# A change to a kernel

A Trainium2 kernel in Tile for eight cores. Each change is traced through the code before it is run; then its result is given, and at the end why.

## The inputs

From the reference program:

~~~python
D_MODEL = 1024
BATCH = 1
SEQ = 512
DEPTH = 2
CHUNK = 64
Q_BLOCK = 128
EPS = 1e-6
D_PLE = 256
D_FF = 2816
A_HEADS = 8
A_KV_HEADS = 2
A_HEAD_DIM = 64
A_WINDOW = 128
A_WINDOW_CHUNKS = A_WINDOW // CHUNK
S5_CH = 256
S5_GROUP = 16
S5_GROUPS = S5_CH // S5_GROUP
S5_STATE = 64
C_HEADS = 8
C_HEAD_DIM = 64
C_Q_RANK = 256
C_KV_RANK = 128
IDX_HEADS = 4
IDX_DIM = 64
TOPK_MAX = 256
D_HEADS = 4
D_HEAD_DIM = 64
EV_WIDTHS = (A_HEADS * A_HEAD_DIM, A_KV_HEADS * A_HEAD_DIM, A_KV_HEADS * A_HEAD_DIM, S5_CH)
EV_IN = A_HEADS * A_HEAD_DIM + 2 * A_KV_HEADS * A_HEAD_DIM + S5_CH
EV_OUT = A_HEADS * A_HEAD_DIM + S5_CH
OD_WIDTHS = (C_Q_RANK, C_KV_RANK, IDX_DIM, IDX_HEADS,
             2 * D_HEADS * D_HEAD_DIM, 2 * D_HEADS * D_HEAD_DIM, 2 * D_HEADS * D_HEAD_DIM)
OD_IN = C_Q_RANK + C_KV_RANK + IDX_DIM + IDX_HEADS + 6 * D_HEADS * D_HEAD_DIM
OD_OUT = C_HEADS * C_HEAD_DIM + 2 * D_HEADS * D_HEAD_DIM
kernel_name = 'hybrid_streaming_encoder'
~~~

The reference program's inputs, by name, type and shape, before any split over the cores:

~~~text
x: bfloat16 [1, 512, 1024]
p: bfloat16 [2, 1, 512, 256]
norms: bfloat16 [2, 4, 1024]
ffn_w_gate: bfloat16 [2, 2, 1024, 2816]
ffn_w_up: bfloat16 [2, 2, 1024, 2816]
ffn_w_down: bfloat16 [2, 2, 2816, 1024]
ple_w_gate: bfloat16 [2, 1024, 1024]
ple_w_proj: bfloat16 [2, 256, 1024]
ev_w_in: bfloat16 [1, 1024, 1024]
ev_w_out: bfloat16 [1, 768, 1024]
a_sinks: bfloat16 [1, 8]
s5_lam_re: bfloat16 [1, 16, 64]
s5_lam_im: bfloat16 [1, 16, 64]
s5_log_dt: bfloat16 [1, 16]
s5_b_re: bfloat16 [1, 16, 64, 16]
s5_b_im: bfloat16 [1, 16, 64, 16]
s5_c_re: bfloat16 [1, 16, 16, 64]
s5_c_im: bfloat16 [1, 16, 16, 64]
s5_d: bfloat16 [1, 16, 16]
s5_w_glu: bfloat16 [1, 256, 256]
od_w_in: bfloat16 [1, 1024, 1988]
od_w_out: bfloat16 [1, 1024, 1024]
c_q_norm: bfloat16 [1, 256]
c_kv_norm: bfloat16 [1, 128]
c_w_uq: bfloat16 [1, 256, 512]
c_w_uk: bfloat16 [1, 128, 8, 64]
c_w_uv: bfloat16 [1, 128, 8, 64]
c_w_qidx: bfloat16 [1, 256, 256]
d_lam_q1: bfloat16 [1, 64]
d_lam_k1: bfloat16 [1, 64]
d_lam_q2: bfloat16 [1, 64]
d_lam_k2: bfloat16 [1, 64]
d_head_norm: bfloat16 [1, 128]
final_norm: bfloat16 [1024]
~~~

## The kernel

This version passes the check below. Parts that the changes do not touch are left out, as marked.

~~~python
import math
from concourse import mybir
import concourse.bass as bass
from concourse.masks import make_identity
from concourse.kernels.custom_comms.mesh import tile_mesh_allgather_device, tile_mesh_alltoall_device
RG = [list(range(8))]
ORD = {mybir.EngineType.PE, mybir.EngineType.DVE}
ALL = ("core_a", "core_b", "hbm")
BF = mybir.dt.bfloat16
F16 = mybir.dt.float16
F32 = mybir.dt.float32
I32 = mybir.dt.int32
AF = mybir.ActivationFunctionType
OP = mybir.AluOpType
AX = mybir.AxisListType
EPS = 1e-6
NEG = -1e30
LAM_INIT = 0.8 - 0.6 * math.exp(-0.3)
def input_shard_spec():
    return {
        "p": (None, None, ALL, None),
        "ffn_w_gate": (None, None, None, ALL),
        "ffn_w_up": (None, None, None, ALL),
        "ffn_w_down": (None, None, ALL, None),
    }
def kernel(tc, ins, outs):
    nc = tc.nc
    out = outs[0]
    V, S, G, T = nc.vector, nc.scalar, nc.gpsimd, nc.tensor
# ... lines 30 to 32 left out
    with es:
# ... lines 34 to 37 left out
        def PS(tag="ms"):
            return psp.tile([128, 512], F32, name="ps_" + tag, tag=tag, bufs={"gu": 4, "dn": 2, "ms": 2}[tag])
        def mm(o, l, r, start, stop):
            return T.matmul(o, l, r, start=start, stop=stop)
        def W(shape, dt=F32, name="w", bufs=1, tag=None):
            return work.tile(shape, dt, name=name, tag=tag or name, bufs=bufs)
        W0 = W
        def C(shape, dt=F32, name="c"):
            return cpool.tile(shape, dt, name=name)
# ... lines 47 to 49 left out
        DEPI = mybir.DependencyInfo(mybir.DependencyClass.Sync, mybir.DependencyReason.DATA)
        def load(dst, src, after=None):
            d = nc.sync.dma_start(out=dst, in_=src)
            if after is not None:
                tc.add_manual_dep(d.ins, after.ins.name, DEPI, reason="pace")
            return d
        def alloc_ffn():
            return (wpool.tile([128, 8, 352], BF, name="wg", bufs=2), wpool.tile([128, 8, 352], BF, name="wu", bufs=2),
                    wpool.tile([128, 3, 1024], BF, name="wd", bufs=2))
        def load_gu(n, w, after=None):
            i, s_ = n // 2, n % 2
            load(w[0][:], ins["ffn_w_gate"][i, s_].rearrange("(k p) f -> p k f", p=128), after)
            load(w[1][:], ins["ffn_w_up"][i, s_].rearrange("(k p) f -> p k f", p=128), after)
        def load_d(n, w, after=None):
            src = ins["ffn_w_down"][n // 2, n % 2]
            load(w[2][:, 0:2, :], src[0:256].rearrange("(k p) f -> p k f", p=128), after)
            load(w[2][0:96, 2, :], src[256:352], after)
        rowsA = W([9, 1024], BF, "rowsA", tag="t2b")
        S.dma_start(out=rowsA[0:8, :], in_=ins["norms"].rearrange("i n d -> (i n) d"))
        S.dma_start(out=rowsA[8:9, :], in_=ins["final_norm"][:].unsqueeze(0))
# ... lines 70 to 75 left out
        def WS(shape, dt=F32, name="w", bufs=1, tag=None):
            return sp_.tile(shape, dt, name=name, tag=tag or name, bufs=bufs)
        def lda(dst, src):
            nc.sync.dma_start(out=dst, in_=src)
# ... lines 80 to 96 left out
        early2 = wpool.tile([128, 8192], BF, name="early2", tag="win2")
        wplp = [early2[:, 2048 * i:2048 * i + 2048].rearrange("p (k f) -> p k f", k=2) for i in range(2)]
        early1 = wpool.tile([128, 4096], F32, name="early1", tag="wpl")
        wevin = wpool.tile([128, 8, 1028], BF, name="wevin", tag="win")
        wglu = C([128, 2, 256], BF, "wglu")
        wevout = wpool.tile([128, 6, 1024], BF, name="wevout", tag="wout")
# ... lines 103 to 116 left out
        def loads_b(after):
            evi = ins["ev_w_in"][0].rearrange("(k p) f -> p k f", p=128)
            for g2 in range(2):
                for m in range(4):
                    load(wevin[:, :, 128 * m + 64 * g2:128 * m + 64 * g2 + 64],
                         evi[:, :, 256 * g2 + 64 * m:256 * g2 + 64 * m + 64], after)
            load(wglu[:], ins["s5_w_glu"][0].rearrange("(k p) f -> p k f", p=128), after)
            wo = ins["ev_w_out"][0]
            for g2 in range(2):
                load(wevout[64 * g2:64 * g2 + 64, 0:4, :], wo[256 * g2:256 * g2 + 256].rearrange("(m d) f -> d m f", d=64), after)
            load(wevout[:, 4:6, :], wo[512:768].rearrange("(c p) f -> p c f", p=128), after)
# ... lines 128 to 133 left out
        idb = C([128, 128], BF, "idb")
# ... lines 135 to 156 left out
        def own_x():
            psx = PS()
            for k in range(8):
                mm(psx[:, 64 * k:64 * k + 64], xt[:, 128 * k:128 * k + 128], idb[0:64, 0:64], True, True)
            pv = psx[:].rearrange("p (k t) -> p k t", k=8)
            for hf in range(2):
                h[hf] = W([128, 8, 32], F32, "h%d" % hf, bufs=2)
                V.tensor_copy(h[hf][:], pv[:, :, 32 * hf:32 * hf + 32])
        ev0 = [W([128, 2, 8, 256], BF, "ev0_%d" % hf, tag="er%d" % hf) for hf in range(2)]
        idv = idb[:].rearrange("p (r q t) -> p r q t", r=2, q=2)
        def x_tr(ps, hf, k, b):
            mm(ps[:, 256 * (k % 2) + 64 * b:256 * (k % 2) + 64 * b + 64], xa[:, b, 128 * k:128 * k + 128], idv[:, :, hf, :], True, True)
        def x_split(ps, hf, k2, lo=True):
            for k in (2 * k2, 2 * k2 + 1):
                src = ps[:, 256 * (k % 2):256 * (k % 2) + 256]
                if hf == 0 and k2 % 2 == 1:
                    V.tensor_scalar(ev0[hf][:, 0, k, :], src, gT[:, k, 0:1], None, OP.mult)
                else:
                    S.activation(ev0[hf][:, 0, k, :], src, AF.Copy, scale=gT[:, k, 0:1])
            if lo:
                x_lo(ps, hf, k2)
        def x_lo(ps, hf, k2):
            for k in (2 * k2, 2 * k2 + 1):
                V.scalar_tensor_tensor(ev0[hf][:, 1, k, :], ps[:, 256 * (k % 2):256 * (k % 2) + 256], gT[:, k, 0:1], ev0[hf][:, 0, k, :], OP.mult, OP.subtract)
# ... lines 181 to 203 left out
        def x_front1(k2):
            ps = PS("ms")
            for k in (2 * k2, 2 * k2 + 1):
                for b in range(4):
                    x_tr(ps, 1, k, b)
            x_split(ps, 1, k2)
        def x_rstd():
            ps2 = PS("ms")
            mm(ps2[:], onesf[:], xd[:].rearrange("p b t -> p (b t)"), True, True)
            S.copy(rb[:].rearrange("p q (r t) -> p r q t", t=32), ps2[:].rearrange("p (r q t) -> p r q t", q=2, t=32))
        def rstd_a(lhs_list, n, T_, nm):
            ps = PS()
            for a, l in enumerate(lhs_list):
                mm(ps[0:T_, 0:1], l, invn[n], a == 0, a == len(lhs_list) - 1)
            v = W([128, 1], F32, "v" + nm, bufs=2)
            V.tensor_scalar(v[0:T_], ps[0:T_, 0:1], EPS, None, OP.add)
            r = W([128, 1], F32, "r" + nm, bufs=2)
            G.tensor_tensor(r[0:T_], v[0:T_], nhalf[0:T_], OP.pow)
            return r, r
        def rstd_b(d, T_):
            ps2 = PS()
            mm(ps2[:, 0:T_], d[0:T_, 0:1].broadcast_to([T_, 128]), idf[0:T_, 0:T_], True, True)
            return ps2[:, 0:T_]
        def rstd_bc(lhs_list, n, T_, nm):
            return rstd_b(rstd_a(lhs_list, n, T_, nm)[1], T_)
        def warm(n, tag="gu"):
            ps = PS(tag)
            for _ in range(n):
                mm(ps[:], idb[:], wz[:], True, True)
        def norm_a(hf, gi):
            ht = h[hf]
            sq = W([128, 8, 32], F32, "sq%d" % hf)
            S.activation(sq[:], ht[:], AF.Square)
            hg = W([128, 8, 32], F32, "hg%d" % hf)
            V.tensor_mul(hg[:], ht[:], gT[:, :, gi:gi + 1].broadcast_to([128, 8, 32]))
            r, d = rstd_a([sq[:, k, :] for k in range(8)], 1024, 32, "n%d" % hf)
            return hg, r, d
        def norm_b(hf, st, hi, lo=None, nw=0):
            hg, _, d = st
            r = rstd_b(d, 32)
            if nw:
                warm(nw)
            rbc = r.unsqueeze(1).broadcast_to([128, 8, 32])
            V.tensor_mul(hi, hg[:], rbc)
            if lo is not None:
                hn = W([128, 8, 32], F32, "hn%d" % hf)
                V.tensor_mul(hn[:], hg[:], rbc)
                V.tensor_sub(lo, hn[:], hi)
        def front_b(hf, st, nj):
            sn = W([128, nj, 8, 32], F16, "sn%d_%d" % (hf, nj), tag="sn%d" % hf)
            norm_b(hf, st, sn[:, 0], sn[:, 1] if nj == 2 else None)
            ev = W([128, nj, 8, 8, 32], F16, "ev%d_%d" % (hf, nj), tag="er%d" % hf)
            for j in range(nj):
                tile_mesh_allgather_device(tc, ev[:, j].rearrange("p r k t -> p r (k t)"), sn[:, j].rearrange("p k t -> p (k t)"),
                                           "R p f -> S p R f", replica_groups=RG, stream=("h%d", "g%d")[j] % hf)
            return lambda j, k: ev[:, j, :, k, :]
        def ffn_mid(hf, ev, w, nj, hooks, rb=None, fine=False):
            def at(k, *a):
                if k in hooks:
                    hooks[k](*a)
            wg, wu, wd = w
            ah = W([128, 3, 2, 256], F16, "ah%d" % hf)
            for m in range(3):
                M = 128 if m < 2 else 96
                psg, psu = PS("gu"), PS("gu")
                GU = [(psg, wg), (psu, wu)]
# ... lines 270 to 301 left out
            def down(ps, m2, ks):
                for mi in range(2):
                    m = 2 * m2 + mi
                    for k in ks:
                        M = 128 if k < 2 else 96
                        for j in range(nj):
                            mm(ps[:, 256 * mi:256 * mi + 256], wd[0:M, k, 128 * m:128 * m + 128], ah[0:M, k, j, :],
                               mi == 0 and k == 0 and j == 0, mi == 1 and k == 2 and j == nj - 1)
# ... lines 310 to 313 left out
            for m2 in range(4):
# ... lines 315 to 326 left out
                for i_, (a_, n_) in enumerate(pieces):
                    if a_ + n_ == 2 * m2 + 2:
                        tile_mesh_alltoall_device(tc, pv[i_], part[:, :, a_:a_ + n_, :].rearrange("p s m t -> p s (m t)"),
                                                  "R p S f -> S p R f", replica_groups=RG, stream=("h%d", "g%d", "i%d")[i_] % hf)
                at("d%d" % m2)
            return [(a_, n_, v_) for (a_, n_), v_ in zip(pieces, pv)]
# ... lines 333 to 348 left out
        def setup_b1():
            pT = WS([128, 2, 2, 64], BF, "pT")
            ps = PS()
            for i in range(2):
                for k in range(2):
                    mm(ps[:, 128 * i + 64 * k:128 * i + 64 * k + 64], pt[:, i, 128 * k:128 * k + 128], idb[0:64, 0:64], True, True)
            V.tensor_copy(pT[:].rearrange("p i k t -> p (i k t)"), ps[:, 0:256])
            c["pp"] = []
            for i in range(2):
# ... lines 358 to 362 left out
                S.activation(pp[:].rearrange("p k t -> p (k t)"), ps[:], AF.Copy, scale=0.5)
                c["pp"].append(pp)
            sinkT = C([128, 4], F32, "sinkT")
            V.tensor_scalar(sinkT[:], sinkb[:], -1.0, None, OP.mult)
# ... lines 367 to 384 left out
        def setup_a1():
# ... lines 386 to 393 left out
            G.memset(bigm[:, 0:512], 0.0)
            G.memset(bigm[:, 512:1024], NEG)
            pm8 = C([128, 8], F32, "pm8")
            V.memset(pm8[:], 0.0)
            V.memset(pm8[:, 0:1], NEG)
            pm = C([128, 1], F32, "pm")
            V.tensor_copy(pm[:], pm8[:, bass.ds(pid, 1)])
# ... lines 401 to 403 left out
            c["pmb"] = pmb
            vmb = C([128, 512], BF, "vmb")
            V.tensor_copy(vmb[:], bigm[:, bass.ds(448 - 64 * pid, 512)])
            sel2 = C([64, 128], F32, "sel2")
            V.tensor_copy(sel2[:, 0:64], idf[0:64, 0:64])
            V.tensor_copy(sel2[:, 64:128], idf[0:64, 0:64])
            c["vmb"], c["sel2"] = vmb, sel2
            vm2 = C([128, 256], F32, "vm2")
            perm = C([128, 128], F32, "perm")
            selm = C([128, 2, 128], BF, "selm")
            G.memset(selm[:], 0.0)
            for n in range(2):
# ... lines 416 to 418 left out
                for g in range(2):
                    G.tensor_scalar(selm[pr, n, 64 * g:64 * g + 64], idf[pr, pr], -NEG, 0.0, OP.mult, OP.add)
            c["vm2"], c["perm"], c["selm"] = vm2, perm, selm
            qz, qlz = C([128, 4, 192], F16, "qz"), C([64, 4, 192], F16, "qlz")
# ... lines 423 to 448 left out
        def setup_a2():
            lr, li, th, tf, mag, lrdt = [sv[k_] for k_ in ("lr", "li", "th", "tf", "mag", "lrdt")]
            NT = 71
# ... lines 452 to 454 left out
            MAGIC = 12582912.0
# ... lines 456 to 460 left out
            PI = 3.1415925
            V.tensor_scalar(ang[:], ang[:], PI, -PI, OP.min, OP.max)
            st = early1[:, 0:8 * NT].rearrange("p (j t) -> p j t", j=8)
            ct = early1[:, 8 * NT:16 * NT].rearrange("p (j t) -> p j t", j=8)
            V.tensor_scalar(nn[:], ang[:], math.pi / 2, -2 * math.pi, OP.is_gt, OP.mult)
            V.scalar_tensor_tensor(nn[:], ang[:], math.pi / 2, nn[:], OP.add, OP.add)
            V.tensor_scalar(nn[:], nn[:], PI, -PI, OP.min, OP.max)
            S.activation(st[:], ang[:], AF.Sin)
            S.activation(ct[:], nn[:], AF.Sin)
            c["st"], c["ct"] = st, ct
        def setup_a3():
            lr, li, mag, mp, st, ct = [sv[k_] for k_ in ("lr", "li", "mag", "mp")] + [c["st"], c["ct"]]
            pw = []
            for nm, tb in (("pwr", ct), ("pwi", st)):
# ... lines 475 to 478 left out
                V.tensor_copy(sl[:], full[:, :, bass.ds(7 - pid, 8)])
                pw.append(sl)
            c["pw"] = pw
            dec = early1[:, 1136:1648].rearrange("p (j t) -> p j t", j=8)
# ... lines 483 to 497 left out
            for nm, (a, b, op) in (("zr", (am1, ai, OP.add)), ("zi", (ai, am1, OP.subtract))):
# ... lines 499 to 502 left out
                V.tensor_mul(q[:], q[:], rden[:])
                z.append(q)
            c["z"] = z
        def setup_f(n_):
            z = c["z"]
            zr, zi = [q[:].unsqueeze(2).broadcast_to([128, 8, 64]) for q in z]
            ct, st = c["ct"][:, :, 0:64], c["st"][:, :, 0:64]
            ft = WS([128, 8, 64], F32, "ft_")
            c.setdefault("f", [])
            for n, (ta, tb, op) in list(enumerate([(ct, st, OP.add), (st, ct, OP.subtract)]))[n_:n_ + 1]:
                f = early1[:, 2832 + 512 * n:3344 + 512 * n].rearrange("p (j t) -> p j t", j=8)
                G.tensor_mul(ft[:], zi, tb)
                V.tensor_mul(f, zr, ta)
                V.tensor_tensor(f, f if n == 0 else ft[:], ft[:] if n == 0 else f, op)
                c["f"].append(f)
        def setup_b2p():
            sv["NB"], sv["NC"] = [], []
            for n in range(2):
                NB = WS([128, 1184], BF, "NB%d" % n)
                G.memset(NB[:], 0.0)
                for g2 in range(2):
                    for jj in range(2):
                        dst = NB[64 * g2:64 * g2 + 64, 512 * jj + 16 * g2:512 * jj + 16 * g2 + 640].rearrange("p (q s) -> p q s", s=160)[:, :, 0:16]
                        V.tensor_copy(dst, bnat[64 * g2:64 * g2 + 64, n, 4 * jj:4 * jj + 4, :])
                sv["NB"].append(NB)
            pi_ = WS([128, 1], I32, "pi_")
            G.iota(pi_[:], [[0, 1]], base=0, channel_multiplier=1)
# ... lines 530 to 533 left out
            for n in range(2):
                NC = WS([128, 2, 128], BF, "NC%d" % n)
                for hh in range(2):
                    if n == 0:
                        V.tensor_scalar(NC[:, :, 64 * hh:64 * hh + 64], cnat[:, n], par[:, hh:hh + 1], None, OP.mult)
                    else:
                        V.tensor_scalar(NC[:, :, 64 * hh:64 * hh + 64], cnat[:, n], par[:, hh:hh + 1], -1.0, OP.mult, OP.mult)
                sv["NC"].append(NC)
            c["BT"] = [early2[:, 4096 + 1024 * n:5120 + 1024 * n].rearrange("p (j s) -> p j s", j=8) for n in range(2)]
            c["CT"] = [early1[:, 1648 + 592 * n:2240 + 592 * n].bitcast(BF) for n in range(2)]
        def setup_bt(n):
            for jj in range(2):
                ps = PS()
                for q in range(4):
                    j = 4 * jj + q
                    mm(ps[:, 128 * q:128 * q + 128], sv["NB"][n][:, 128 * j:128 * j + 128], idb[:], True, True)
                S.copy(c["BT"][n][:, 4 * jj:4 * jj + 4, :].rearrange("p a b -> p (a b)"), ps[:])
        def setup_ct(n):
            CT = c["CT"][n]
            G.memset(CT[:], 0.0)
            ps = PS()
            for cc in range(2):
                mm(ps[:, 128 * cc:128 * cc + 128], sv["NC"][n][:, cc, :], idb[:], True, True)
            for cc in range(2):
                dst = CT[:, 512 * cc:512 * cc + 640].rearrange("p (q s) -> p q s", s=160)[:, :, 0:32]
                S.copy(dst, ps[:, 128 * cc:128 * cc + 128].rearrange("p (q s) -> p q s", s=32))
        def hilo(hi, lo, src):
            S.copy(hi, src)
            V.tensor_sub(lo, src, hi)
        def mixer0(c):
            with tc.sbuf_pool(name="mx0", bufs=1) as mp_:
                mixer0_(c, lambda shape, dt=F32, name="w", bufs=1, tag=None: mp_.tile(shape, dt, name=name, tag=tag or name, bufs=bufs))
        def mixer0_(c, W):
            with tc.manual_schedule(engines=ORD):
                mixer0_body(c, W, c["hnh"])
        def mixer0_body(c, W, hnh):
            KJ = [(k, j) for k in range(8) for j in range(2)]
            psu = PS("gu")
            for m in range(2):
                for n, (k, j) in enumerate(KJ):
                    mm(psu[:, 64 * m:64 * m + 64], wevin[:, k, 768 + 128 * m:896 + 128 * m], hnh[:, j, k, :], n == 0, n == 15)
            uT = W([128, 2, 64], F32, "uT")
            uh = W([128, 2, 2, 64], F16, "uh")
# ... lines 577 to 579 left out
            S.copy(uT[:], pu)
            psb = [PS("dn"), PS("dn")]
            for n in range(2):
                for j in range(8):
                    for i in range(2):
                        mm(psb[n][:, 64 * j:64 * j + 64], c["BT"][n][:, j, :], uh[:, i, j // 4, :], i == 0, i == 1)
            psk = PS("gu")
            for n, (k, j) in enumerate(KJ):
                mm(psk[:, 0:64], wevin[:, k, 512:640], hnh[:, j, k, :], n == 0, n == 15)
            for n, (k, j) in enumerate(KJ):
                mm(psk[0:64, 64:192], hnh[:, j, k, :], wevin[:, k, 640:768], n == 0, n == 15)
            kvp = W([128, 192], F32, "kvp")
            G.memset(kvp[64:128, 64:192], 0.0)
            S.copy(kvp[:, 0:64], psk[:, 0:64])
            S.copy(kvp[0:64, 64:192], psk[0:64, 64:192])
            kva = W0([128, 8, 192], F32, "kva", tag="part0")
            tile_mesh_allgather_device(tc, kva[:], kvp[:], "R p f -> S p R f", replica_groups=RG, stream="kv")
            psq = PS("gu")
            for m in range(4):
                for n, (k, j) in enumerate(KJ):
                    lw = wevin[:, k, 128 * m:128 * m + 128]
                    q_ = mm(psq[:, 64 * m:64 * m + 64], lw, hnh[:, j, k, :], n == 0, n == 15)
            qbd = c["qbd"]
            for g2 in range(2):
# ... lines 604 to 625 left out
            ea = W([128, 8, 16], F32, "s5ea")
            tile_mesh_allgather_device(tc, ea[:], ends[:].rearrange("p a b -> p (a b)"), "R p f -> S p R f", replica_groups=RG, stream="s5")
            kcat = W([128, 128], F32, "kcat")
            vprev = W([64, 128], F32, "vprev")
# ... lines 630 to 632 left out
            V.tensor_copy(vprev[:].unsqueeze(1), kva[0:64, bass.ds(prev, 1), 64:192])
            pss = PS("gu")
            for m in range(4):
                mm(pss[:, 128 * m:128 * m + 128], qbd[:, m, :], kcat[:], True, False)
                mm(pss[:, 128 * m:128 * m + 128], idb[:], c["pmb"][:], False, True)
            s3 = pss[:].rearrange("p (m k) -> p m k", m=4)
            mx = W([128, 4], F32, "mx0")
            V.tensor_reduce(mx[:], s3, AX.X, OP.max, negate=True)
            V.tensor_tensor(mx[:], mx[:], c["nsink"][:], OP.min)
            e = W([128, 4, 128], F32, "e0")
# ... lines 643 to 674 left out
            for b in range(2):
                ps = PS("gu")
                for m in range(4):
                    mm(ps[0:64, 128 * m:128 * m + 128], e[:, m, 64 * b:64 * b + 64], dg[:, m, :], True, True)
                S.copy(pT[:, b, :], ps[0:64, :])
            pso = PS("gu")
            mm(pso[:], vprev[:], pT[:, 0, :], True, False)
            mm(pso[:], kvp[0:64, 64:192], pT[:, 1, :], False, True)
            oc = W([128, 2, 6, 64], F16, "oc0")
            o4 = pso[:].rearrange("p (m g t) -> p m g t", m=4, g=2)
            for g2 in range(2):
                pr = slice(64 * g2, 64 * g2 + 64)
                S.copy(oc[pr, 0, 0:4, :], o4[pr, :, g2, :])
            V.tensor_mul(a2[:], st, ri[:])
            V.tensor_sub(a1[:], a1[:], a2[:])
# ... lines 690 to 696 left out
            for g2 in range(2):
                pr = slice(64 * g2, 64 * g2 + 64)
                V.tensor_sub(oc[pr, 1, 0:4, :], o4[pr, :, g2, :], oc[pr, 0, 0:4, :])
            psy = [PS("dn"), PS("dn")]
            PH = [(0, 0), (1, 0), (0, 1), (1, 1)]
            for n, i in PH:
                for cc in range(2):
                    for q in range(4):
                        j = 4 * cc + q
                        mm(psy[cc][:, 0:64], c["CT"][n][:, 128 * j:128 * j + 128], sh[:, n, i, 64 * j:64 * j + 64],
                           (n, i) == PH[0] and q == 0, (n, i) == PH[3] and q == 3)
            pso1 = out_proj(oc, wevout, range(4), 2, None, True)
            y = W([128, 2, 64], F32, "s5y")
            for cc in range(2):
# ... lines 711 to 720 left out
            V.tensor_sub(wh[:, 1], w2[:], wh[:, 0])
            psz = PS("gu")
            out_add(pso1)
            for m in range(2):
# ... lines 725 to 731 left out
            V.scalar_tensor_tensor(t2[:], t2[:], 1.0, w2[:], OP.add, OP.mult)
            V.tensor_scalar(oc[:, 0, 4:6, :], t2[:], 0.25, None, OP.mult)
            V.scalar_tensor_tensor(oc[:, 1, 4:6, :], t2[:], 0.25, oc[:, 0, 4:6, :], OP.mult, OP.subtract)
            out_proj(oc, wevout, range(4, 6), 2)
        def out_proj(oc, w, ks, nj, eng=None, defer=False):
            ps = PS("dn" if eng else "gu")
            nk = len(ks)
            for m in range(8):
                n = 0
                for k in ks:
                    for j in range(nj):
                        mm(ps[:, 64 * m:64 * m + 64], w[:, k, 128 * m:128 * m + 128], oc[:, j, k, :], n == 0, n == nk * nj - 1)
                        n += 1
            if defer:
                return ps
            out_add(ps, eng)
        def out_add(ps, eng=None):
            pv = ps[:].rearrange("p (k t) -> p k t", k=8)
            for hf in range(2):
                hn = W([128, 8, 32], F32, "h%d" % hf, bufs=2)
                if eng is None:
                    V.tensor_add(hn[:], h[hf][:], pv[:, :, 32 * hf:32 * hf + 32])
                else:
                    dl = W([128, 8, 32], F32, "dl%d" % hf, tag="hg%d" % hf)
                    S.copy(dl[:], pv[:, :, 32 * hf:32 * hf + 32])
                    eng.tensor_add(hn[:], h[hf][:], dl[:])
                h[hf] = hn
        def ple_b(hf, st, nj):
            sn = W([128, 2, 8, 32], F16, "psn%d" % hf, tag="sn%d" % hf)
            norm_b(hf, st, sn[:, 0], sn[:, 1] if nj == 2 else None)
            return sn
        def ple_mm(hf, sn, wpl, nj):
            ps = PS("ms")
            w_ = 32 * nj
            for m in range(8):
                for k in range(8):
                    mm(ps[:, w_ * m:w_ * m + w_], wpl[:, k, 128 * m:128 * m + 128], sn[:, 0:nj, k, :], k == 0, k == 7)
            return ps
# ... lines 770 to 782 left out
        def mixer1(*a):
            with tc.sbuf_pool(name="mx1", bufs=1) as mp_:
                mixer1_(*a, lambda shape, dt=F32, name="w", bufs=1, tag=None: mp_.tile(shape, dt, name=name, tag=tag or name, bufs=bufs))
        def mixer1_(c, wod, wod2, wodout, wuq, wuv, wqi2, wukT, W):
            with tc.manual_schedule(engines=ORD):
                mixer1_body(c, wod, wod2, wodout, wuq, wuv, wqi2, wukT, W, c["hnh"])
        def mixer1_body(c, wod, wod2, wodout, wuq, wuv, wqi2, wukT, W, hnh):
            KJ = [(k, j) for j in range(2) for k in range(8)]
            vmb = c["vmb"]
            psk = PS("gu")
            for n, (k, j) in enumerate(KJ):
                mm(psk[:, 0:64], wod[:, k, 384:512], hnh[:, j, k, :], n == 0, n == 15)
            X0 = W([128, 64], F16, "X0")
            S.copy(X0[:], psk[:, 0:64])
            V.tensor_sub(X0[64:128], psk[64:128, 0:64], X0[64:128])
            A0 = W([128, 8, 64], F16, "A0")
            tile_mesh_allgather_device(tc, A0[:], X0[:], "R p f -> S p R f", replica_groups=RG, stream="kv")
            psq = PS("gu")
            for m in range(2):
                for n, (k, j) in enumerate(KJ):
                    mm(psq[:, 64 * m:64 * m + 64], wod[:, k, 128 * m:128 * m + 128], hnh[:, j, k, :], n == 0, n == 15)
            cqh = W([128, 2, 2, 64], F16, "cqh")
            for k in range(2):
# ... lines 806 to 808 left out
            S.activation(sqq[:].rearrange("p a b -> p (a b)"), psq[:, 0:128], AF.Square)
            psw = PS("dn")
            for n, (k, j) in enumerate(KJ):
                mm(psw[0:64, 0:4], hnh[:, j, k, :], wod[:, k, 512:516], n == 0, n == 15)
            psc = PS("dn")
            for n, (k, j) in enumerate(KJ):
                mm(psc[:, 0:64], wod[:, k, 256:384], hnh[:, j, k, :], n == 0, n == 15)
            ckv = W([128, 64], F32, "ckv")
            qz, qlz = c["qz"], c["qlz"]
            for a in range(2):
                psi = PS("gu")
                for hh in range(2):
                    n = 0
                    for j in range(2):
                        for k in range(2):
                            mm(psi[:, 64 * hh:64 * hh + 64], wqi2[:, k, 2 * a + hh, :], cqh[:, j, k, :], n == 0, n == 3)
                            n += 1
                pv_ = psi[:, 0:128].rearrange("p (h t) -> p h t", h=2)
# ... lines 827 to 831 left out
            G.tensor_mul(sqk[:], ckv[:], ckv[:])
            widx = W([64, 4], F32, "widx")
            V.tensor_scalar(widx[:], psw[0:64, 0:4], rqt[0:64, 0:1], 1.0 / 16, OP.mult, OP.mult)
            psd = PS("dn")
            for m in range(4):
                for k in range(8):
                    mm(psd[:, 64 * m:64 * m + 64], wod2[:, k, 128 * m:128 * m + 128], hnh[:, 0, k, :], k == 0, k == 7)
            X2 = W([128, 256], F16, "X2")
            S.copy(X2[:], psd[:, 0:256])
            A2v = W0([64, 8, 512], F16, "A2v", tag="part0")
            slot1 = W0([128, 2048], F32, "slot1", tag="part1")
            A2k = slot1[:, 0:1024].bitcast(F16).rearrange("p (r f) -> p r f", r=8)
            tile_mesh_allgather_device(tc, A2k, X2[:], "R p f -> S p R f", replica_groups=RG, stream="s5")
            w128 = W([128, 4], F32, "w128")
            s_er0 = W0([128, 4, 512], F32, "s_er0", tag="er0")
            s_er1 = W0([128, 4, 512], F32, "s_er1", tag="er1")
            isc, iwk = s_er0[:, 0, 0:256], s_er0[:, 1, 0:256]
            for hh in range(4):
                ps = PS("gu")
                for n, (q_, rows) in enumerate(((qz, 128), (qlz, 64))):
                    for b in range(2):
                        mm(ps[:, 0:256], q_[:, hh, 64 - 64 * b:192 - 64 * b], A0[0:rows, 4 * b:4 * b + 4, :], n + b == 0, n + b == 2)
                if hh == 0:
                    psw2 = PS("ms")
                    mm(psw2[:, 0:4], c["sel2"][:], widx[:], True, True)
                    V.tensor_copy(w128[:], psw2[:, 0:4])
                    _, dk_ = rstd_a([sqk[:]], 128, 64, "cv")
                rl = s_er0[:, 2 + hh // 2, 256 * (hh % 2):256 * (hh % 2) + 256]
                S.activation(rl, ps[:, 0:256], AF.Relu)
                V.scalar_tensor_tensor(isc, rl, w128[:, hh:hh + 1], c["vm2"][:] if hh == 0 else isc, OP.mult, OP.add)
            r = rstd_b(dk_, 64)
            X1 = W([128, 64], F16, "X1")
            V.scalar_tensor_tensor(X1[:], ckv[:], rT[:, 20:21], r, OP.mult, OP.mult)
            A1 = W([128, 8, 64], F16, "A1")
            tile_mesh_allgather_device(tc, A1[:], X1[:], "R p f -> S p R f", replica_groups=RG, stream="kv")
            REP = -3e38
            SL = s_er0[:, 1, 256:384]
            rounds = iter(range(16))
            def topk(n):
                for _ in range(n):
                    r_ = next(rounds)
                    t8, src = SL[:, 8 * r_:8 * r_ + 8], iwk if r_ else isc
                    V.max(t8, src)
                    if r_ < 15:
                        V.match_replace(iwk, t8, src, REP)
            topk(6)
            psv = PS("dn")
            for k in range(8):
                mm(psv[0:64, :], hnh[:, 0, k, :], wod2[:, k, 512:1024], k == 0, k == 7)
            X3 = W([64, 512], F16, "X3")
            S.copy(X3[:], psv[0:64, :])
            tile_mesh_allgather_device(tc, A2v[:], X3[:], "R p f -> S p R f", replica_groups=RG, stream="s5")
            psd = PS("dn")
            for m in range(4):
                for k in range(8):
                    mm(psd[:, 64 * m:64 * m + 64], wod[:, k, 516 + 128 * m:644 + 128 * m], hnh[:, 0, k, :], k == 0, k == 7)
            dqbd = c["dqbd"]
            for g2 in range(2):
                pr = slice(64 * g2, 64 * g2 + 64)
                S.activation(dqbd[pr, :, 64 * g2:64 * g2 + 64], psd[pr, 0:256].rearrange("p (m t) -> p m t", m=4), AF.Copy, scale=0.125)
            oc = W([128, 1, 8, 64], F16, "oc1")
            od = W([128, 4, 64], F32, "od")
            odn = W([128, 4, 64], F32, "odn")
            psL = []
            def diff_logits():
                hh = len(dl)
                ps = PS("dn")
                mm(ps[:], dqbd[:, hh, :], A2k[:, :, 64 * hh:64 * hh + 64], True, False)
                mm(ps[:], idb[:], vmb[:], False, True)
                dl.append(ps)
            dl = []
            rq = W([128, 64], F32, "rq")
            S.copy(rq[:], rstd_b(dq_, 64))
            psq2 = PS("gu")
            for m in range(4):
                n = 0
                for k in range(2):
                    for j in range(2):
                        mm(psq2[:, 64 * m:64 * m + 64], wuq[:, k, 128 * m:128 * m + 128], cqh[:, j, k, :], n == 0, n == 3)
                        n += 1
            qraw = W([128, 4, 64], F32, "qraw")
            S.activation(qraw[:].rearrange("p a b -> p (a b)"), psq2[:, 0:256], AF.Copy, scale=0.125)
            qbd = c["qbd2"]
            for g2 in range(2):
                pr = slice(64 * g2, 64 * g2 + 64)
                G.tensor_mul(qbd[pr, :, 64 * g2:64 * g2 + 64], qraw[pr], rq[pr].unsqueeze(1).broadcast_to([64, 4, 64]))
            ckT = W([128, 4, 128], F16, "ckT")
            pst = PS("gu")
            for b in range(4):
                mm(pst[:, 128 * b:128 * b + 128], A1[:, 2 * b:2 * b + 2, :].rearrange("p a b -> p (a b)"), idh[:], True, True)
            S.copy(ckT[:].rearrange("p a b -> p (a b)"), pst[:])
            diff_logits()
            diff_logits()
            psl = PS("gu")
            for m in range(4):
                mm(psl[:, 128 * m:128 * m + 128], wukT[:, m, :], qbd[:, m, :], True, True)
            ql = W([128, 4, 128], F16, "ql")
            c["hookC"](S.copy(ql[:].rearrange("p a b -> p (a b)"), psl[:]))
            def merge_lists():
                psP = PS("ms")
                mm(psP[:, 0:128], c["perm"][:], SL[:], True, True)
                rev = psP[:, 0:128][:, ::-1]
                mxv = s_er0[:, 1, 384:512]
                thr, cle, share, need = [W([128, 1], F32, n_) for n_ in ("thr", "cle", "share", "need")]
                V.tensor_tensor(mxv[:], SL[:], rev, OP.max)
                V.tensor_reduce(thr[:], mxv[:], AX.X, OP.min)
                eq, le, tie, smb = [W([128, 256], BF, n_) for n_ in ("eq", "le", "tie", "smb")]
                cum = s_er0[:, 0, 256:512]
                V.tensor_scalar(eq[:], isc, thr[:, 0:1], None, OP.is_equal)
                V.tensor_scalar(le[:], isc, thr[:, 0:1], None, OP.is_le, OP.add, accum_out=cle[:])
                V.scalar_tensor_tensor(mxv[0:64], SL[0:64], 1.0, rev[0:64], OP.mult, OP.is_ge, accum_out=share[0:64])
                V.scalar_tensor_tensor(mxv[64:128], SL[64:128], 1.0, rev[64:128], OP.mult, OP.is_gt, accum_out=share[64:128])
                V.tensor_scalar(need[:], share[:], cle[:, 0:1], -256.0, OP.add, OP.add)
                V.tensor_tensor_scan(cum[:], eq[:], eq[:], 0.0, OP.add, OP.bypass)
                V.scalar_tensor_tensor(tie[:], cum[:], need[:, 0:1], eq[:], OP.is_le, OP.mult)
                V.tensor_sub(smb[:], tie[:], le[:])
                return smb
            for hh in range(4):
                ps = dl[hh]
                mx = W([128, 1], F32, "dmx", bufs=2)
                V.tensor_reduce(mx[:], ps[:], AX.X, OP.max, negate=True)
                e = W([128, 512], F16, "sme", bufs=2)
                sm_ = W([128, 1], F32, "ds", bufs=2)
                S.activation(e[:], ps[:], AF.Exp, bias=mx[:, 0:1], accum_out=sm_[:])
                pl = PS("gu")
                mm(pl[:], ql[:, hh, :], A1[:], True, False)
                mm(pl[:], idb[:], vmb[:], False, False)
                psL.append(pl)
                topk(1)
                rs = W([128, 1], F32, "dr", bufs=2)
                V.reciprocal(rs[:], sm_[:])
                D = W([128, 64], F16, "dD", bufs=2)
                G.tensor_scalar(D[:], c["idst"][:], rs[:, 0:1], None, OP.mult)
                topk(1)
                if hh < 2:
                    diff_logits()
                pa = PS("ms")
                for r_ in range(8):
                    mm(pa[0:64, 64 * r_:64 * r_ + 64], e[:, 64 * r_:64 * r_ + 64], D[:], True, True)
                if hh == 3:
                    topk(2)
                    smb = merge_lists()
                aT = W([64, 8, 64], F16, "daT", bufs=2)
                S.copy(aT[:].rearrange("p a b -> p (a b)"), pa[0:64, :])
                psO = PS("ms")
                for r_ in range(8):
                    mm(psO[:, 0:64], A2v[:, r_, 128 * hh:128 + 128 * hh], aT[:, r_, :], r_ == 0, r_ == 7)
                S.copy(od[:, hh, :], psO[:, 0:64])
                S.activation(odn[:, hh, :], psO[:, 0:64], AF.Copy, scale=c["hn2"][:, 0:1])
            sqo = W([128, 256], F32, "sqo")
            odf = od[:].rearrange("p a b -> p (a b)")
            G.tensor_mul(sqo[:], odf, odf)
            d_ = [rstd_a([sqo[:, 128 * b:128 * b + 128]], 128, 128, ("ck", "cv")[b])[1] for b in range(2)]
            pT = s_er1[:, 2:4].rearrange("p a b -> p (a b)").bitcast(F16).rearrange("p (b m q) -> p b m q", b=4, m=4)
            mxs = W([128, 4], F32, "cmx")
            sms = W([128, 4], F32, "cs")
            rss = W([128, 4], F16, "cr")
            rsf = W([128, 4], F32, "crf")
            es = [slot1[:, 1024 + 256 * m:1280 + 256 * m].bitcast(F16) for m in range(4)]
            for m in range(4):
                for b in range(2):
                    mm(psL[m][:, 256 * b:256 * b + 256], c["selm"][:, b], smb[:], False, b == 1)
            psD = PS("dn")
            def diff_norm():
                for b in range(2):
                    r = rstd_b(d_[b], 128)
                    rs_ = W([128, 128], F32, "rs_", bufs=2)
                    S.copy(rs_[:], r)
                    G.tensor_mul(oc[:, 0, 4 + 2 * b:6 + 2 * b, :].rearrange("p a b -> p (a b)"), rs_[:], odn[:, 2 * b:2 * b + 2, :].rearrange("p a b -> p (a b)"))
            diff_norm()
            def oproj(ms, ks):
                for m in ms:
                    for k in ks:
                        mm(psD[:, 64 * m:64 * m + 64], wodout[:, k, 128 * m:128 * m + 128], oc[:, 0, k, :], m == 0 and k == 4, m == 7 and k == 3)
            def lat_t(m, cp, tag="ms"):
                for b0, b1, f in [(0, 4, cp)] if cp else [(0, 2, S.copy), (2, 4, V.tensor_copy)]:
                    pa = PS(tag)
                    for b in range(b0, b1):
                        mm(pa[:, 128 * (b - b0):128 * (b - b0) + 128], es[m][:, 128 * b:128 * b + 128], idh[:], True, True)
                    f(pT[:, b0:b1, m, :], pa[:, 0:128 * (b1 - b0)].rearrange("p (b q) -> p b q", b=b1 - b0))
            rsb = s_er1[:, 0]
            cx = W([128, 4, 128], F16, "cx")
            def lat_r(a):
                psR = PS("dn" if a == 0 else "gu")
                for m in range(2):
                    mm(psR[:, 128 * m:128 * m + 128], rss[:, a + m:a + m + 1].broadcast_to([128, 128]), idh[:], True, True)
                S.copy(rsb[:, 128 * a:128 * a + 256], psR[:, 0:256])
            def lat_c(a):
                ps = PS("gu")
                for b in range(4):
                    mm(ps[:, 0:256], ckT[:, b, :], pT[:, b, a:a + 2].rearrange("p m q -> p (m q)"), b == 0, b == 3)
                V.tensor_mul(cx[:, a:a + 2].rearrange("p a b -> p (a b)"), ps[:, 0:256], rsb[:, 128 * a:128 * a + 256])
            def lat_v(a):
                for g, tag, f in ((0, "gu", V.tensor_copy), (1, "ms", S.copy)):
                    psV = PS(tag)
                    pr = slice(64 * g, 64 * g + 64)
                    for m in range(2):
                        mm(psV[:, 64 * m:64 * m + 64], wuv[:, 128 * (a + m):128 * (a + m) + 128], cx[:, a + m, pr], True, True)
                    f(oc[pr, 0, a:a + 2, :].rearrange("p a b -> p (a b)"), psV[pr, 0:128])
            for m in range(4):
                V.tensor_reduce(mxs[:, m:m + 1], psL[m][:], AX.X, OP.max, negate=True)
                S.activation(es[m][:], psL[m][:], AF.Exp, bias=mxs[:, m:m + 1], accum_out=sms[:, m:m + 1])
            oproj(range(0, 3), range(4, 8))
            lat_t(0, V.tensor_copy)
            oproj(range(3, 5), range(4, 8))
            V.reciprocal(rsf[:, 0:2], sms[:, 0:2])
            G.tensor_copy(rss[:, 0:2], rsf[:, 0:2])
            lat_t(1, V.tensor_copy)
            oproj(range(5, 7), range(4, 8))
            lat_t(2, S.copy, "gu")
            oproj(range(7, 8), range(4, 8))
            V.reciprocal(rsf[:, 2:4], sms[:, 2:4])
            G.tensor_copy(rss[:, 2:4], rsf[:, 2:4])
            lat_t(3, None)
            lat_r(0)
            lat_r(2)
            lat_c(0)
            lat_c(2)
            lat_v(0)
            lat_v(2)
            oproj(range(8), range(0, 2))
            oproj(range(8), range(2, 4))
            out_add(psD)
        ev = [lambda j, k, hf=hf: ev0[hf][:, j, k, :] for hf in range(2)]
        x_front0()
        warm(5)
        ms0.__exit__(None, None, None)
        psr = PS("dn")
        mm(psr[:, 0:22], rowsB[:], idb[0:22, 0:22], True, True)
        V.tensor_copy(rT[:], psr[:, 0:22])
        wuq = C([128, 2, 512], BF, "wuq")
        wqi = C([128, 2, 256], BF, "wqi")
        wuk = C([128, 512], BF, "wuk")
        wuv = C([128, 512], BF, "wuv")
        M1 = {}
        def load_ffn(n, i):
            ffw[n] = alloc_ffn()
            load_gu(n, ffw[n], i)
            load_d(n, ffw[n], i)
        def load_od1(i):
            M1["wod"] = wpool.tile([128, 8, 1028], BF, name="wod", tag="win")
            odi = ins["od_w_in"][0].rearrange("(k p) f -> p k f", p=128)
            load(M1["wod"][:, :, 0:448], odi[:, :, 0:448], i)
            load(M1["wod"][:, :, 448:1028], odi[:, :, 384:964], i)
        def load_od2(i):
            M1["wod2"] = wpool.tile([128, 8, 1024], BF, name="wod2", tag="win2")
            load(M1["wod2"][:], ins["od_w_in"][0].rearrange("(k p) f -> p k f", p=128)[:, :, 964:1988], i)
        def load_od3(i):
            M1["wodout"] = wpool.tile([128, 8, 1024], BF, name="wodout", tag="wout")
            load(M1["wodout"][:], ins["od_w_out"][0].rearrange("(k p) f -> p k f", p=128), i)
        def load_pl(l):
            def f(i):
                M1["wpl%d" % l] = wpool.tile([128, 8, 1024], BF, name="wpl", tag="wpl", bufs=1)
                load(M1["wpl%d" % l][:], ins["ple_w_gate"][l].rearrange("(k p) f -> p k f", p=128), i)
            return f
        def load_small(i):
            load(wuk[:], ins["c_w_uk"][0].rearrange("r h d -> r (h d)"), i)
            load(wuq[:], ins["c_w_uq"][0].rearrange("(k p) f -> p k f", p=128), i)
            load(wqi[:], ins["c_w_qidx"][0].rearrange("(k p) f -> p k f", p=128), i)
            load(wuv[:], ins["c_w_uv"][0].rearrange("r h d -> r (h d)"), i)
        c["hnh"] = W([128, 2, 8, 64], F16, "hnh", tag="t2a")
        c["hookB"] = lambda i: (load_od1(i), load_ffn(2, i))
        c["hookC"] = load_pl(1)
        R, N = {}, {}
        def mixer_norm(hf, gi, at_a, at_b):
            sl = slice(32 * hf, 32 * hf + 32)
            hn = c["hnh"]
            return {at_a: lambda *a: N.__setitem__(hf, norm_a(hf, gi)),
                    at_b: lambda *a: norm_b(hf, N[hf], hn[:, 0, :, sl], hn[:, 1, :, sl])}
        def mixer_norm_now(hf, gi, nw=2):
            st = norm_a(hf, gi)
            warm(nw)
            sl = slice(32 * hf, 32 * hf + 32)
            norm_b(hf, st, c["hnh"][:, 0, :, sl], c["hnh"][:, 1, :, sl], 4)
        def ple0_steps(hf):
            st = {}
            def fin():
                ple_fin(hf, 0, st["ps"])
                N[hf] = norm_a(hf, 4)
            return {"g0": lambda *a: ffn_recv(hf, R[hf]),
                    "G1": lambda: N.__setitem__(hf, norm_a(hf, 3)),
                    "U1": lambda: st.__setitem__("sn", ple_b(hf, N[hf], 2)),
                    "G2": lambda: st.__setitem__("ps", ple_mm(hf, st["sn"], M1["wpl0"], 2)),
                    "U2": fin,
                    "e": lambda: ev.__setitem__(hf, front_b(hf, N[hf], 2))}
        def merge(*ds):
            out_ = {}
            for d in ds:
                for k, f in d.items():
                    out_.setdefault(k, []).append(f)
            return {k: (lambda *a, fs=fs: [f(*a) for f in fs]) for k, fs in out_.items()}
        R[0] = ffn_mid(0, ev[0], ffw[0], 2, {
# ... lines 1124 to 1140 left out
        def fronts(gi, nj):
            st = [norm_a(hf, gi) for hf in range(2)]
            warm(1)
            ev[0] = front_b(0, st[0], nj)
            ev[1] = front_b(1, st[1], nj)
            warm(8)
        with tc.manual_schedule(engines=ORD):
# ... lines 1148 to 1150 left out
            R[0] = ffn_mid(0, ev[0], ffw[2], 2, merge({"g1": lambda i: (load_small(i), load_ffn(3, i))}, ple0_steps(1)))
            c["hnh"] = W([128, 2, 8, 64], F16, "hnh", tag="t2a")
            R[1] = ffn_mid(1, ev[1], ffw[2], 2, merge({"m0": lambda: ffn_recv(0, R[0])}, mixer_norm(0, 5, "m1", "m2")), None, True)
            psk = PS("ms")
            for m in range(4):
                mm(psk[:, 128 * m:128 * m + 128], wuk[:, 128 * m:128 * m + 128], idb[:], True, True)
            wukT = C([128, 4, 128], F16, "wukT")
            S.copy(wukT[:].rearrange("p a b -> p (a b)"), psk[:])
# ... lines 1159 to 1164 left out
            mixer_norm_now(1, 5, 3)
        mixer1(c, M1["wod"], M1["wod2"], M1["wodout"], wuq, wuv, wqi2, wukT)
        oTs = [W([32, 1024], BF, "oT%d" % hf, tag=("t2a", "t2b")[hf]) for hf in range(2)]
        def final_a(hf):
# ... lines 1169 to 1184 left out
        def final_t(st, b):
            ps = PS("gu")
            for k in range(4):
                for j in range(2):
                    mm(ps[0:32, 128 * k:128 * k + 128], st[0][:, j, 4 * b + k, :], idb[:], j == 0, j == 1)
            return ps
        def final_e(hf, st, b, ps):
            r = st[1]
            if b == 0:
                S.activation(oTs[hf][:, 0:512], ps[0:32, :], AF.Copy, scale=r[0:32, 0:1])
            else:
                V.tensor_scalar(oTs[hf][:, 512:1024], ps[0:32, :], r[0:32, 0:1], None, OP.mult)
        ov = out[0].rearrange("(r q p) f -> q p r f", q=2, p=32)
        def final_s(hf, np_):
            oall = wpool.tile([32, np_, 8, 1024 // np_], BF, name="oall%d" % hf, tag=("win", "win2")[hf])
            for i in range(np_):
                w_ = 1024 // np_
                tile_mesh_allgather_device(tc, oall[:, i], oTs[hf][:, w_ * i:w_ * i + w_], "R p f -> S p R f", replica_groups=RG, stream=("h%d", "g%d")[i] % hf)
                nc.sync.dma_start(out=ov[hf][:, :, w_ * i:w_ * i + w_], in_=oall[:, i])
        with tc.manual_schedule(engines=ORD):
# ... lines 1205 to 1231 left out
~~~

## The check

Each version is built for the chip and then run in the instruction-level simulator with its race detector on. The run must end, and the outputs must be finite and agree with the reference within bounds. A version can fail by a data race, a semaphore race, a deadlock, NaN or inf, wrong values, a read of memory that it has not written, or a refusal by the build. The simulator fills memory that was never written with NaN and refuses most reads of bytes that still belong to an earlier tile. Tile gives a tile its slot at its first write; tiles of one tag take their slots in the order in which the code first writes them, while other ready work may be reordered; a deadlock over slots is found when the kernel is built.

## Change 1, to the kernel above

~~~diff
--- before.py
+++ after.py
@@ -874,14 +874,8 @@
                     V.max(t8, src)
                     if r_ < 15:
                         V.match_replace(iwk, t8, src, REP)
-            topk(6)
-            psv = PS("dn")
-            for k in range(8):
-                mm(psv[0:64, :], hnh[:, 0, k, :], wod2[:, k, 512:1024], k == 0, k == 7)
-            X3 = W([64, 512], F16, "X3")
-            S.copy(X3[:], psv[0:64, :])
-            tile_mesh_allgather_device(tc, A2v[:], X3[:], "R p f -> S p R f", replica_groups=RG, stream="s5")
-            psd = PS("dn")
+            topk(3)
+            psd = PS("gu")
             for m in range(4):
                 for k in range(8):
                     mm(psd[:, 64 * m:64 * m + 64], wod[:, k, 516 + 128 * m:644 + 128 * m], hnh[:, 0, k, :], k == 0, k == 7)
@@ -900,6 +894,8 @@
                 mm(ps[:], idb[:], vmb[:], False, True)
                 dl.append(ps)
             dl = []
+            diff_logits()
+            diff_logits()
             rq = W([128, 64], F32, "rq")
             S.copy(rq[:], rstd_b(dq_, 64))
             psq2 = PS("gu")
@@ -915,25 +911,33 @@
             for g2 in range(2):
                 pr = slice(64 * g2, 64 * g2 + 64)
                 G.tensor_mul(qbd[pr, :, 64 * g2:64 * g2 + 64], qraw[pr], rq[pr].unsqueeze(1).broadcast_to([64, 4, 64]))
+            psv = PS("gu")
+            for k in range(8):
+                mm(psv[0:64, :], hnh[:, 0, k, :], wod2[:, k, 512:1024], k == 0, k == 7)
+            X3 = W([64, 512], F16, "X3")
+            S.copy(X3[:], psv[0:64, :])
+            tile_mesh_allgather_device(tc, A2v[:], X3[:], "R p f -> S p R f", replica_groups=RG, stream="s5")
             ckT = W([128, 4, 128], F16, "ckT")
             pst = PS("gu")
             for b in range(4):
                 mm(pst[:, 128 * b:128 * b + 128], A1[:, 2 * b:2 * b + 2, :].rearrange("p a b -> p (a b)"), idh[:], True, True)
             S.copy(ckT[:].rearrange("p a b -> p (a b)"), pst[:])
-            diff_logits()
-            diff_logits()
             psl = PS("gu")
             for m in range(4):
                 mm(psl[:, 128 * m:128 * m + 128], wukT[:, m, :], qbd[:, m, :], True, True)
             ql = W([128, 4, 128], F16, "ql")
             c["hookC"](S.copy(ql[:].rearrange("p a b -> p (a b)"), psl[:]))
+            for m in range(4):
+                pl = PS("gu")
+                mm(pl[:], ql[:, m, :], A1[:], True, False)
+                psL.append(pl)
             def merge_lists():
                 psP = PS("ms")
                 mm(psP[:, 0:128], c["perm"][:], SL[:], True, True)
                 rev = psP[:, 0:128][:, ::-1]
                 mxv = s_er0[:, 1, 384:512]
                 thr, cle, share, need = [W([128, 1], F32, n_) for n_ in ("thr", "cle", "share", "need")]
-                V.tensor_tensor(mxv[:], SL[:], rev, OP.max)
+                V.scalar_tensor_tensor(mxv[:], SL[:], NEG / 10, rev, OP.max, OP.max)
                 V.tensor_reduce(thr[:], mxv[:], AX.X, OP.min)
                 eq, le, tie, smb = [W([128, 256], BF, n_) for n_ in ("eq", "le", "tie", "smb")]
                 cum = s_er0[:, 0, 256:512]
@@ -953,10 +957,6 @@
                 e = W([128, 512], F16, "sme", bufs=2)
                 sm_ = W([128, 1], F32, "ds", bufs=2)
                 S.activation(e[:], ps[:], AF.Exp, bias=mx[:, 0:1], accum_out=sm_[:])
-                pl = PS("gu")
-                mm(pl[:], ql[:, hh, :], A1[:], True, False)
-                mm(pl[:], idb[:], vmb[:], False, False)
-                psL.append(pl)
                 topk(1)
                 rs = W([128, 1], F32, "dr", bufs=2)
                 V.reciprocal(rs[:], sm_[:])
@@ -968,9 +968,6 @@
                 pa = PS("ms")
                 for r_ in range(8):
                     mm(pa[0:64, 64 * r_:64 * r_ + 64], e[:, 64 * r_:64 * r_ + 64], D[:], True, True)
-                if hh == 3:
-                    topk(2)
-                    smb = merge_lists()
                 aT = W([64, 8, 64], F16, "daT", bufs=2)
                 S.copy(aT[:].rearrange("p a b -> p (a b)"), pa[0:64, :])
                 psO = PS("ms")
@@ -981,24 +978,22 @@
             sqo = W([128, 256], F32, "sqo")
             odf = od[:].rearrange("p a b -> p (a b)")
             G.tensor_mul(sqo[:], odf, odf)
+            topk(5)
             d_ = [rstd_a([sqo[:, 128 * b:128 * b + 128]], 128, 128, ("ck", "cv")[b])[1] for b in range(2)]
+            smb = merge_lists()
             pT = s_er1[:, 2:4].rearrange("p a b -> p (a b)").bitcast(F16).rearrange("p (b m q) -> p b m q", b=4, m=4)
             mxs = W([128, 4], F32, "cmx")
             sms = W([128, 4], F32, "cs")
             rss = W([128, 4], F16, "cr")
             rsf = W([128, 4], F32, "crf")
             es = [slot1[:, 1024 + 256 * m:1280 + 256 * m].bitcast(F16) for m in range(4)]
+            rbs = [rstd_b(d_[b], 128) for b in range(2)]
+            for b in range(2):
+                V.tensor_mul(oc[:, 0, 4 + 2 * b:6 + 2 * b, :].rearrange("p a b -> p (a b)"), rbs[b], odn[:, 2 * b:2 * b + 2, :].rearrange("p a b -> p (a b)"))
             for m in range(4):
                 for b in range(2):
                     mm(psL[m][:, 256 * b:256 * b + 256], c["selm"][:, b], smb[:], False, b == 1)
             psD = PS("dn")
-            def diff_norm():
-                for b in range(2):
-                    r = rstd_b(d_[b], 128)
-                    rs_ = W([128, 128], F32, "rs_", bufs=2)
-                    S.copy(rs_[:], r)
-                    G.tensor_mul(oc[:, 0, 4 + 2 * b:6 + 2 * b, :].rearrange("p a b -> p (a b)"), rs_[:], odn[:, 2 * b:2 * b + 2, :].rearrange("p a b -> p (a b)"))
-            diff_norm()
             def oproj(ms, ks):
                 for m in ms:
                     for k in ks:
@@ -1031,15 +1026,13 @@
             for m in range(4):
                 V.tensor_reduce(mxs[:, m:m + 1], psL[m][:], AX.X, OP.max, negate=True)
                 S.activation(es[m][:], psL[m][:], AF.Exp, bias=mxs[:, m:m + 1], accum_out=sms[:, m:m + 1])
-            oproj(range(0, 3), range(4, 8))
             lat_t(0, V.tensor_copy)
-            oproj(range(3, 5), range(4, 8))
             V.reciprocal(rsf[:, 0:2], sms[:, 0:2])
             G.tensor_copy(rss[:, 0:2], rsf[:, 0:2])
             lat_t(1, V.tensor_copy)
-            oproj(range(5, 7), range(4, 8))
+            oproj(range(0, 4), range(4, 8))
             lat_t(2, S.copy, "gu")
-            oproj(range(7, 8), range(4, 8))
+            oproj(range(4, 8), range(4, 8))
             V.reciprocal(rsf[:, 2:4], sms[:, 2:4])
             G.tensor_copy(rss[:, 2:4], rsf[:, 2:4])
             lat_t(3, None)
~~~

### Trace

**Step 1. The hunks, in order.**
- Hunk 1: `topk(6)` becomes `topk(3)`. The block `psv`/`X3`/gather into `A2v` leaves this place, and the second `psd` moves from tag "dn" to "gu".
- Hunk 2: two `diff_logits()` calls come right after `dl = []`, before `rq` (tag "dn").
- Hunk 3: `psv` (now "gu"), `X3` and the gather follow `qbd`; the two old `diff_logits()` calls go. Four `pl` tiles in "gu" are written right after `ql`. In `merge_lists`, `mxv` becomes `V.scalar_tensor_tensor(mxv[:], SL[:], NEG / 10, rev, OP.max, OP.max)`.
- Hunk 4: the `pl` block leaves the head loop, and its `vmb` matmul is gone.
- Hunk 5: `topk(2)` and `merge_lists()` leave trip 3.
- Hunk 6: `topk(5)`, then `d_`, then `merge_lists()`. Two `rstd_b` results are held in "ms", and DVE multiplies straight from PSUM into `oc`; `diff_norm` and `rs_` go.
- Hunk 7: `oproj` for k 4 to 7 is split as m 0–3 and 4–7, after `lat_t(1)` and after `lat_t(2)`.

**Step 2. Round count.** The iterator is `rounds = iter(range(16))`. Before: 6 + 4·2 + 2 = 16. After: 3 + 8 + 5 = 16. Round 0 reads `isc`, later ones `iwk`, and round 15 skips `match_replace`. All 128 columns of `SL` are written before `merge_lists()` reads them, and DVE keeps code order through `ORD`.

**Step 3. "dn" slots (two).** The writers in order are `psw`, `psc`, `psd` (for X2), dl0, dl1, dl2, dl3, `psD`, `psR` of `lat_r(0)`.
- dl0 and dl1 take the two banks once `psw`, `psc` and `psd` are released, `psd` after `S.copy(X2[:], ...)`. The read of `psc` lies in omitted lines; `ckv` is already used by `G.tensor_mul(sqk[:], ckv[:], ckv[:])` before this place.
- dl0 and dl1 hold both slots until the head loop. Does anything between need "dn"? `psv` and the second `psd` are now "gu", and `rstd_b` uses "ms". Nothing does.
- In trip 0, dl2 waits on the `mx` reduction and the `Exp` of dl0, both earlier in the trip. Trip 1 is alike for dl3. `psD` then waits on dl2's readers.

The early `diff_logits` need `A2k`, whose gather follows from `X2`, already produced by earlier PE work, and `dqbd`, from `psd`. No cycle.

**Step 4. "gu" slots (four).** The new order is `psd`, `psq2`, `psv`, `pst`, `psl`, pl0, pl1, pl2, pl3. Taking the slots as a ring: `psl` takes `psd`'s slot (freed by the `dqbd` activations), pl0 `psq2`'s (freed by `qraw`), pl1 `psv`'s (freed by `S.copy(X3[:], ...)`), pl2 `pst`'s (freed by `ckT`), pl3 `psl`'s (freed by the `ql` copy, which pl0 also needs). All those readers depend only on earlier PE work.

From there the four `pl` fill the whole tag. Does the loop or the merge ask for "gu"? The loop writes `pa` and `psO` in "ms" and dl in "dn"; `psP` and the norms are "ms". The next "gu" request is `lat_t(2, S.copy, "gu")`, after the four `Exp` reads of `psL`. It closes.

**Step 5. "ms" slots (two), after the loop.** The writers are rstd_a(0), rstd_a(1), `psP`, rstd_b(0), rstd_b(1), then `lat_t(0)`. `psP` needs the first `v` read, rstd_b(0) the second, and rstd_b(1) the last read of `rev` in `share[64:128]`. DVE order is topk(5), v0, v1, merge, two multiplies, so each release precedes its demand. Both `rbs` are live together in exactly two slots, and the two `V.tensor_mul` free them before `lat_t(0)` needs one.

Each multiply has one PSUM input (`rbs[b]`) and one SBUF input (`odn`), with F16 output in SBUF. The Trainium skill (PSUM page) allows VectorE at most one tensor input from PSUM; that holds. Shapes are 128×128 throughout.

**Step 6. Moved `X3` and `A2v`.** Who still holds the inputs? `hnh` has tag t2a, next taken by `oTs` after mixer1; `wod2` has win2, next taken by `oall`. `A2v` is written by the gather before its reader `psO` in code order, and Tile makes the wait. On stream "s5" the order stays X2 then X3, with the "kv" gather of `X1` still earlier than that of X3.

**Step 7. Is the causal mask lost with the `vmb` matmul?** `isc` starts from `c["vm2"]`; the lines that fill `vm2` are left out. Its use as an additive start for the ranking makes it the visibility mask. Key k is visible when 448 − 64·pid + k < 512, that is k < 64(pid + 1).
- pid 0: 64 visible keys. Each lower row of `SL` has 64 real scores, then 64 values near -1e30; each upper row has only the latter. With plain max, thr would be near -1e30 and ties would admit invisible keys; that was what `vmb` covered. Now `mxv` is at least -1e29, so thr = -1e29. `le` is 1 exactly for invisible keys, `eq` is 0 everywhere, `tie` is 0, and `smb` is -1 on each invisible key and 0 on visible ones.
- pid 1: 128 visible keys. `mxv` is the lower row's 128 real scores, and thr is the least of them. Invisible keys have `le` 1 and `tie` 0.
- pid 7: all 512 are visible, real scores lie far above -1e29, and the floor changes nothing.

`need` may be off for pid 0, but it only multiplies `eq`, which is zero.

`selm` carries `-NEG` on a diagonal, so `smb` = -1 adds -1e30. Rows 0–63 hold keys 0–255 (slice 64:192 of `qz`), rows 64–127 the others, and `c["selm"][:, b]` writes columns 256b. The mask covers all 512 columns and both g halves.

**Step 8. The new `scalar_tensor_tensor`.** `SL` is in SBUF, `rev` in PSUM, `NEG / 10` an fp32 immediate, output in SBUF at fp32. One PSUM input; the same instruction with `rev` already forms `share`. All values are finite.

**Step 9. Accumulation flags.** Each `pl` starts with `True` over its whole bank, so the `selm` matmuls with `False` add to set bits, and no other group opens in those banks meanwhile. `psD` begins at m 0, k 4 with start, inside `oproj(range(0, 4), range(4, 8))`, before any other write to it. The other m find cleared bits and overwrite first, the skill's idiom of one `first_mm` and disjoint columns. Stop stays at m 7, k 3. All 8 m × 8 k are covered once.

**Step 10. SBUF and data order.** `rs_` is dropped and no tile is added. `es` uses slot1 columns 1024–2047, apart from `A2k` in 0–1023. `oc[:, 0, 4:8]` is written by DVE before `oproj` reads it, and Tile tracks that.

**Step 11. Weighing.** No fault was found. The riskiest access is `psL` without `vmb`; it is closed by `V.scalar_tensor_tensor(mxv[:], SL[:], NEG / 10, rev, OP.max, OP.max)`, which puts thr above every invisible score. What remains uncertain is the omitted filling of `vm2`. The forecast is that the version passes.

Verdict before the run: it passes the check (chance of passing: 88 in 100).

### Result

The version passed the check.

## Why change 1 passed

A near version read memory that it had not written, or went out of bounds:

~~~text
concourse.bass_interp.WorkerFailure: Worker process crashed during simulation: 2 (exit code 1), 3 (exit code 1), 6 (exit code 1), 7 (exit code 1)
Worker 2 raised RuntimeError: Attempt to read data for sbuf tensor s_er0_3044 (id: 312) accessed memory that's potentially conflicting with
- rc0_2_2472 (line 43, id: 266)
~~~

From that version to this one:

~~~diff
--- before.py
+++ after.py
@@ -969,7 +969,4 @@
                 for r_ in range(8):
                     mm(pa[0:64, 64 * r_:64 * r_ + 64], e[:, 64 * r_:64 * r_ + 64], D[:], True, True)
-                if hh == 3:
-                    topk(2)
-                    smb = merge_lists()
                 aT = W([64, 8, 64], F16, "daT", bufs=2)
                 S.copy(aT[:].rearrange("p a b -> p (a b)"), pa[0:64, :])
@@ -982,5 +979,7 @@
             odf = od[:].rearrange("p a b -> p (a b)")
             G.tensor_mul(sqo[:], odf, odf)
+            topk(5)
             d_ = [rstd_a([sqo[:, 128 * b:128 * b + 128]], 128, 128, ("ck", "cv")[b])[1] for b in range(2)]
+            smb = merge_lists()
             pT = s_er1[:, 2:4].rearrange("p a b -> p (a b)").bitcast(F16).rearrange("p (b m q) -> p b m q", b=4, m=4)
             mxs = W([128, 4], F32, "cmx")
@@ -989,9 +988,11 @@
             rsf = W([128, 4], F32, "crf")
             es = [slot1[:, 1024 + 256 * m:1280 + 256 * m].bitcast(F16) for m in range(4)]
+            rbs = [rstd_b(d_[b], 128) for b in range(2)]
+            for b in range(2):
+                V.tensor_mul(oc[:, 0, 4 + 2 * b:6 + 2 * b, :].rearrange("p a b -> p (a b)"), rbs[b], odn[:, 2 * b:2 * b + 2, :].rearrange("p a b -> p (a b)"))
             for m in range(4):
                 for b in range(2):
                     mm(psL[m][:, 256 * b:256 * b + 256], c["selm"][:, b], smb[:], False, b == 1)
             psD = PS("dn")
-            rbs = [rstd_b(d_[b], 128) for b in range(2)]
             def oproj(ms, ks):
                 for m in ms:
@@ -1026,6 +1027,4 @@
                 V.tensor_reduce(mxs[:, m:m + 1], psL[m][:], AX.X, OP.max, negate=True)
                 S.activation(es[m][:], psL[m][:], AF.Exp, bias=mxs[:, m:m + 1], accum_out=sms[:, m:m + 1])
-            for b in range(2):
-                V.tensor_mul(oc[:, 0, 4 + 2 * b:6 + 2 * b, :].rearrange("p a b -> p (a b)"), rbs[b], odn[:, 2 * b:2 * b + 2, :].rearrange("p a b -> p (a b)"))
             lat_t(0, V.tensor_copy)
             V.reciprocal(rsf[:, 0:2], sms[:, 0:2])
~~~

The change holds because the ranking still runs all sixteen rounds before it is read. `SL` is 128 columns of `s_er0`, and each round fills eight of them through `t8, src = SL[:, 8 * r_:8 * r_ + 8], iwk if r_ else isc`. Here `topk(3)`, eight `topk(1)` calls in the head loop and `topk(5)` make 16, so `SL` is full before `smb = merge_lists()`, which follows `topk(5)` in code.

The near version shows what `topk(5)` prevents. The diff between the two leaves `topk(3)` and the loop's eight `topk(1)` calls alone, so the near version had 3 + 8 + `topk(2)` = 13 rounds. They wrote columns 0 to 103; columns 104 to 127 were never written through `s_er0`. `merge_lists` reads `SL[:]` whole, first in the `c["perm"]` matmul, whose result `rev` every later reader of `SL` there also takes. The message fits: a read of `s_er0_3044` meets bytes still held by `rc0_2_2472`. It does not name the reading instruction, nor say why only workers 2, 3, 6 and 7 are listed.

The deciding rule is the stated check: most reads of bytes that still belong to an earlier tile are refused, as this one was. `iter(range(16))` raises nothing when it is left unfinished. The moved `rbs` and multiplies do not bear on this.

On a chip. No chip run of this version is shown, and a pass in the simulator leaves that open.

The trace in hindsight. The forecast was right. Step 2 decided it: "After: 3 + 8 + 5 = 16", with all 128 columns written before the merge, is the count that the near version misses with 13.

Step 4 has one false phrase: "All those readers depend only on earlier PE work". The `ckT` copy reads `pst`, which needs `A1`, gathered from eight cores' `X1`, and `X1` is a DVE product. The slot order in that step recounts correctly.

Step 11 called the missing `vmb` the riskiest access; the near fault lay in the round count. Steps 3 and 7 rested partly on left-out lines: the read of `psc` and the filling of `vm2`. The pass settles both doubts for this simulated run.

To carry over. When calls that fill a buffer piecewise are split or moved around its reader, recount the pieces written before that reader against the full width it reads; an iterator left unfinished gives no error.
